# Winograd seven-product scheme in the two FFNs: T4 operand formed in the weight tile, and more block pairs per GEMM

A Trainium2 kernel in Tile, reviewed for correctness before it was run.

## The reference

~~~python
import jax, jax.numpy as jnp
from jax import lax
import numpy as np
D_MODEL = 2048
BATCH = 1
SEQ = 256
DEPTH = 1
CHUNK = 64
N_HEADS = 8
HEAD_DIM = 128
ATT_WIDTH = N_HEADS * HEAD_DIM
ROPE_THETA = 500000.0
ROT_DIM = HEAD_DIM // 4
IDX_HEADS = 16
IDX_DIM = 64
IDX_ROT_DIM = IDX_DIM // 4
TOPK_MAX = 256
Q_BLOCK = 128
SGU_LEN = 128
SGU_GROUPS = 8
SGU_GROUP_DIM = 128
SGU_WIDTH = SGU_GROUPS * SGU_GROUP_DIM
D_FF = 5632
EPS = 1e-6
IN_SIZES = [ATT_WIDTH, ATT_WIDTH, ATT_WIDTH,
            IDX_HEADS * IDX_DIM, IDX_DIM, IDX_HEADS,
            SGU_WIDTH, SGU_WIDTH,
            D_MODEL, D_MODEL]
IN_COLS = sum(IN_SIZES)
SPLIT_POINTS = [sum(IN_SIZES[:i + 1]) for i in range(len(IN_SIZES) - 1)]
kernel_name = "hybrid_dsa_gmlp_gated_macaron_block"
def rms_norm(t, g):
    tf = t.astype(jnp.float32)
    y = tf * lax.rsqrt(jnp.mean(tf * tf, axis=-1, keepdims=True) + EPS)
    return (y * g.astype(jnp.float32)).astype(t.dtype)
def rope_tables(positions, rot_dim):
    inv_freq = ROPE_THETA ** (-jnp.arange(0, rot_dim, 2, dtype=jnp.float32) / rot_dim)
    ang = positions.astype(jnp.float32)[..., None] * inv_freq
    return jnp.cos(ang), jnp.sin(ang)
def partial_rope(t, cos, sin):
    half = cos.shape[-1]
    cos = cos.astype(t.dtype)
    sin = sin.astype(t.dtype)
    x1 = t[..., :half]
    x2 = t[..., half:2 * half]
    return jnp.concatenate([x1 * cos - x2 * sin, x2 * cos + x1 * sin, t[..., 2 * half:]], axis=-1)
def swiglu(h, w_gate, w_up, w_down):
    return (jax.nn.silu(h @ w_gate) * (h @ w_up)) @ w_down
def dsa_attention(q, k, v, qi, ki, wi):
    b, s = q.shape[:2]
    topk = min(TOPK_MAX, s // 4)
    nb = s // Q_BLOCK
    key_chunk = jnp.arange(s) // CHUNK
    gather = jax.vmap(lambda t, i: t[i])
    def to_blocks(t):
        return jnp.swapaxes(t.reshape((b, nb, Q_BLOCK) + t.shape[2:]), 0, 1)
    def one_block(args):
        blk, qb, qib, wib = args
        q_chunk = (blk * Q_BLOCK + jnp.arange(Q_BLOCK)) // CHUNK
        admissible = key_chunk[None, :] <= q_chunk[:, None]
        dots = jnp.einsum('bqhd,bsd->bqhs', qib, ki)
        score = jnp.einsum('bqhs,bqh->bqs', jax.nn.relu(dots), wib).astype(jnp.float32)
        score = jnp.where(admissible[None], score, -jnp.inf)
        _, idx = lax.top_k(score, topk)
        valid = key_chunk[idx] <= q_chunk[None, :, None]
        kg = gather(k, idx)
        vg = gather(v, idx)
        logits = jnp.einsum('bqhd,bqkhd->bhqk', qb, kg).astype(jnp.float32) * (HEAD_DIM ** -0.5)
        logits = jnp.where(valid[:, None], logits, -jnp.inf)
        p = jax.nn.softmax(logits, axis=-1).astype(v.dtype)
        return jnp.einsum('bhqk,bqkhd->bqhd', p, vg)
    out = lax.map(one_block, (jnp.arange(nb), to_blocks(q), to_blocks(qi), to_blocks(wi)))
    return jnp.swapaxes(out, 0, 1).reshape(b, s, N_HEADS * HEAD_DIM)
def spatial_gating(u, v, g_v, w_s, b_s):
    b, s, _ = v.shape
    v = rms_norm(v, g_v)
    pos_chunk = jnp.arange(SGU_LEN) // CHUNK
    mask = pos_chunk[None, :] <= pos_chunk[:, None]
    w = jnp.where(mask[None], w_s, jnp.zeros_like(w_s))
    vb = v.reshape(b, s // SGU_LEN, SGU_LEN, SGU_GROUPS, SGU_GROUP_DIM)
    mixed = jnp.einsum('gts,bnsgc->bntgc', w, vb) + jnp.swapaxes(b_s, 0, 1)[:, :, None]
    return u * mixed.reshape(b, s, SGU_WIDTH)
def setup_inputs(seed: int = 0) -> dict:
    key = jax.random.key(seed)
    ks = jax.random.split(key, 24)
    f32 = jnp.float32
    def w(k, shape, fan_in):
        return jax.random.normal(k, shape, f32) * (fan_in ** -0.5)
    def gain(k, n):
        return 1.0 + 0.02 * jax.random.normal(k, (DEPTH, n), f32)
    x = jax.random.normal(ks[0], (BATCH, SEQ, D_MODEL), f32)
    offsets = jax.random.randint(ks[1], (BATCH, 1), 0, 100000, dtype=jnp.int32)
    positions = offsets + jnp.arange(SEQ, dtype=jnp.int32)[None, :]
    return {
        "x": x,
        "positions": positions,
        "norm_ffn1": gain(ks[2], D_MODEL),
        "ffn1_w_gate": w(ks[3], (DEPTH, D_MODEL, D_FF), D_MODEL),
        "ffn1_w_up": w(ks[4], (DEPTH, D_MODEL, D_FF), D_MODEL),
        "ffn1_w_down": w(ks[5], (DEPTH, D_FF, D_MODEL), D_FF),
        "norm_mix": gain(ks[6], D_MODEL),
        "w_in": w(ks[7], (DEPTH, D_MODEL, IN_COLS), D_MODEL),
        "q_norm": gain(ks[8], HEAD_DIM),
        "k_norm": gain(ks[9], HEAD_DIM),
        "idx_k_norm": gain(ks[10], IDX_DIM),
        "sgu_v_norm": gain(ks[11], SGU_WIDTH),
        "sgu_w_s": w(ks[12], (DEPTH, SGU_GROUPS, SGU_LEN, SGU_LEN), SGU_LEN),
        "sgu_b_s": 0.02 * jax.random.normal(ks[13], (DEPTH, SGU_GROUPS, SGU_LEN), f32),
        "w_up_attn": w(ks[14], (DEPTH, ATT_WIDTH, D_MODEL), ATT_WIDTH),
        "w_up_sgu": w(ks[15], (DEPTH, SGU_WIDTH, D_MODEL), SGU_WIDTH),
        "w_out": w(ks[16], (DEPTH, D_MODEL, D_MODEL), D_MODEL),
        "norm_ffn2": gain(ks[17], D_MODEL),
        "ffn2_w_gate": w(ks[18], (DEPTH, D_MODEL, D_FF), D_MODEL),
        "ffn2_w_up": w(ks[19], (DEPTH, D_MODEL, D_FF), D_MODEL),
        "ffn2_w_down": w(ks[20], (DEPTH, D_FF, D_MODEL), D_FF),
    }
def reference(x, positions, norm_ffn1, ffn1_w_gate, ffn1_w_up, ffn1_w_down, norm_mix, w_in,
              q_norm, k_norm, idx_k_norm, sgu_v_norm, sgu_w_s, sgu_b_s, w_up_attn, w_up_sgu,
              w_out, norm_ffn2, ffn2_w_gate, ffn2_w_up, ffn2_w_down):
    b, s, _ = x.shape
    cos_a, sin_a = rope_tables(positions, ROT_DIM)
    cos_i, sin_i = rope_tables(positions, IDX_ROT_DIM)
    idx_w_scale = (IDX_HEADS ** -0.5) * (IDX_DIM ** -0.5)
    for l in range(DEPTH):
        x = x + 0.5 * swiglu(rms_norm(x, norm_ffn1[l]), ffn1_w_gate[l], ffn1_w_up[l], ffn1_w_down[l])
        h = rms_norm(x, norm_mix[l])
        proj = h @ w_in[l]
        q, k, v, qi, ki, wi, u, vs, ga, gb = jnp.split(proj, SPLIT_POINTS, axis=-1)
        q = partial_rope(rms_norm(q.reshape(b, s, N_HEADS, HEAD_DIM), q_norm[l]),
                         cos_a[:, :, None], sin_a[:, :, None])
        k = partial_rope(rms_norm(k.reshape(b, s, N_HEADS, HEAD_DIM), k_norm[l]),
                         cos_a[:, :, None], sin_a[:, :, None])
        v = v.reshape(b, s, N_HEADS, HEAD_DIM)
        qi = partial_rope(qi.reshape(b, s, IDX_HEADS, IDX_DIM), cos_i[:, :, None], sin_i[:, :, None])
        ki = partial_rope(rms_norm(ki, idx_k_norm[l]), cos_i, sin_i)
        y_a = dsa_attention(q, k, v, qi, ki, wi * idx_w_scale)
        y_b = spatial_gating(jax.nn.gelu(u), jax.nn.gelu(vs), sgu_v_norm[l], sgu_w_s[l], sgu_b_s[l])
        merged = jax.nn.sigmoid(ga) * (y_a @ w_up_attn[l]) + jax.nn.sigmoid(gb) * (y_b @ w_up_sgu[l])
        x = x + merged @ w_out[l]
        x = x + 0.5 * swiglu(rms_norm(x, norm_ffn2[l]), ffn2_w_gate[l], ffn2_w_up[l], ffn2_w_down[l])
    return x
_drawn_inputs = setup_inputs
def setup_inputs(seed=0):
    import zlib
    import numpy as np
    out = dict(_drawn_inputs(seed))
    spreads = {}
    factors = {'norm_ffn1': 4.205,
     'norm_mix': 3.34,
     'q_norm': 8.0,
     'k_norm': 8.0,
     'idx_k_norm': 4.703,
     'sgu_v_norm': 8.0,
     'sgu_b_s': 8.0,
     'norm_ffn2': 7.484}
    for name, (base, spread) in spreads.items():
        noise = np.random.default_rng([zlib.crc32(name.encode()), seed]).standard_normal(out[name].shape)
        drawn = base * np.exp(spread * noise) if base else spread * noise
        out[name] = __import__('jax').numpy.asarray(drawn.astype(out[name].dtype))
    for name, factor in factors.items():
        out[name] = (out[name] * factor).astype(out[name].dtype)
    return out
~~~

## The kernel before

This version passed the check below.

Parts that the change does not touch are left out, as marked.

~~~python
import math
from collections import deque
from contextlib import ExitStack
from functools import partial
import numpy as np
import concourse.bass as bass
import concourse.tile as tile
from concourse import mybir
from concourse.masks import make_identity
from concourse._compat import with_exitstack
F32 = mybir.dt.float32
F32R = mybir.dt.float32r
I32 = mybir.dt.int32
U16 = mybir.dt.uint16
AF = mybir.ActivationFunctionType
ALU = mybir.AluOpType
AX = mybir.AxisListType
P = 128
S = 256
NT = S // P
D = 2048
KD = D // P
FF = 5632
KF = FF // P
H = 8
DH = 128
HI = 16
DI = 64
ATT = H * DH
CHUNK = 64
TOPK = 64
SGU = 1024
G = 8
EPS = 1e-6
NEG = -3.0e38
MARK = -3.4e38
PEN = -1.0e30
MAGIC = 1.5 * 2.0 ** 23
MAGIC_HI = 1.5 * 2.0 ** 35
C_Q, C_K, C_V, C_QI, C_U, C_VS, C_GA, C_GB = 0, 1024, 2048, 3072, 4176, 5200, 6224, 8272
QIK = HI * DI + DI + HI
# ... lines 42 to 55 left out
def block_kernel(ctx: ExitStack, tc: tile.TileContext, x, positions, norm_ffn1, ffn1_w_gate, ffn1_w_up,
# ... lines 57 to 59 left out
    const = ctx.enter_context(tc.tile_pool(name="const", bufs=1))
    act = ctx.enter_context(tc.tile_pool(name="act", bufs=1))
    wraw = ctx.enter_context(tc.tile_pool(name="wraw", bufs=3))
    wsp = ctx.enter_context(tc.tile_pool(name="wsp", bufs=4))
    tmp = ctx.enter_context(tc.tile_pool(name="tmp", bufs=8))
    small = ctx.enter_context(tc.tile_pool(name="small", bufs=4))
    psA = ctx.enter_context(tc.tile_pool(name="psA", bufs=6, space=bass.MemoryType.PSUM))
    psT = ctx.enter_context(tc.tile_pool(name="psT", bufs=2, space=bass.MemoryType.PSUM))
# ... lines 68 to 71 left out
    def ttile(shape=None):
        return tmp.tile(shape or [P, 512], F32, tag="t", name=uid("t"))
    def stile(n):
        return small.tile([P, n], F32, tag=f"s{n}", name=uid("s"))
    def bank(shape=None):
        return psA.tile(shape or [P, 512], F32, tag="acc", name=uid("acc"))
    def trbank(shape):
        return psT.tile(shape, F32, tag="tr", name=uid("tr"))
# ... lines 80 to 87 left out
    const.tile([P, 152], F32, name="pad")
    xres = act.tile([P, NT, D], F32, tag="xres", name="xres")
# ... lines 90 to 92 left out
    gT = const.tile([P, 3 * KD], F32, name="gT")
# ... lines 94 to 98 left out
    ident = const.tile([P, P], F32, name="ident")
    make_identity(nc, ident)
    ones = const.tile([P, P], F32, name="ones")
    nc.gpsimd.memset(ones, 1.0)
    mhalf = const.tile([P, 8], F32, name="mhalf")
    nc.gpsimd.memset(mhalf, -0.5)
    warm = const.tile([P, 8], F32, name="warm")
# ... lines 106 to 108 left out
        nc.tensor.transpose(tr[:, :KD], g, ident[:KD, :KD])
        nc.vector.tensor_copy(gT[:, i * KD:(i + 1) * KD], tr[:, :KD])
    rows = {}
    bT = const.tile([P, G], F32, name="bT")
    gq = const.tile([P, DH], F32, name="gq")
    gk = const.tile([P, DH], F32, name="gk")
    gki = const.tile([P, DI], F32, name="gki")
    def small_loads():
        rows["r"] = r = ttile([KD, 3, P])
        load_gain(nc.gpsimd, r[:, 0, :], norm_mix)
        load_gain(nc.gpsimd, r[:, 1, :], norm_ffn2)
        nc.gpsimd.dma_start(r[:G, 2, :], sgu_b_s[0])
        nc.gpsimd.dma_start(gq, q_norm.to_broadcast([P, DH]))
        nc.gpsimd.dma_start(gk, k_norm.to_broadcast([P, DH]))
        nc.gpsimd.dma_start(gki, idx_k_norm.to_broadcast([P, DI]))
    def small_turns():
        r = rows["r"]
        turn_gain(1, r[:, 0, :])
        turn_gain(2, r[:, 1, :])
        tr = trbank([P, 512])
        nc.tensor.transpose(tr[:, :G], r[:G, 2, :], ident[:G, :G])
        nc.vector.tensor_copy(bT, tr[:, :G])
    NF = 24
    cosA = const.tile([P, NT, 32], F32, name="cosA")
    sinA = const.tile([P, NT, 32], F32, name="sinA")
    cosI = const.tile([P, NT, 16], F32, name="cosI")
    sinI = const.tile([P, NT, 16], F32, name="sinI")
    def rope_tables():
        posi = small.tile([P, NT], I32, tag="posi", bufs=1, name="posi")
        nc.gpsimd.dma_start(posi, positions[0, :].rearrange("(t p) -> p t", p=P))
        posf = stile(2)
        nc.vector.tensor_copy(posf, posi)
        invf = small.tile([P, NF], F32, tag="invf", bufs=1, name="invf")
        for i, v in enumerate(inv_freq(32) + inv_freq(16)):
            nc.gpsimd.memset(invf[:, i:i + 1], v)
        W = NT * NF
        ang = small.tile([P, NT, NF], F32, tag="ang", bufs=1, name="ang")
        for t in range(NT):
            nc.vector.tensor_scalar(ang[:, t, :], invf, posf[:, t:t + 1], None, op0=ALU.mult)
        angr = small.tile([P, W], F32R, tag="angr", bufs=1, name="angr")
        av = ang.rearrange("p t f -> p (t f)")
        nc.vector.tensor_copy(angr, av)
        a2 = small.tile([P, 2, W], F32, tag="a2", bufs=1, name="a2")
        nc.vector.tensor_copy(a2[:, 0, :], angr.bitcast(F32))
        nc.vector.tensor_sub(a2[:, 1, :], av, angr.bitcast(F32))
        NP_ = 5
        pr = ttile([P, NP_, 2 * W])
        rn = ttile([P, NP_, 2 * W])
        for i, v in enumerate(inv_two_pi_pieces(NP_, 12)):
            nc.vector.tensor_scalar(pr[:, i, :], a2.rearrange("p h w -> p (h w)"), v, None, op0=ALU.mult)
        for m in (MAGIC_HI, MAGIC):
            nc.vector.tensor_scalar(rn, pr, m, m, op0=ALU.add, op1=ALU.subtract)
            nc.vector.tensor_sub(pr, pr, rn)
        fr = stile(W)
        nc.vector.tensor_reduce(fr, pr.rearrange("p k (h w) -> p w k h", h=2), AX.XY, ALU.add)
        fn = stile(W)
        nc.vector.tensor_scalar(fn, fr, MAGIC, MAGIC, op0=ALU.add, op1=ALU.subtract)
        nc.vector.tensor_sub(fr, fr, fn)
        two_pi = 2.0 * math.pi
        lim = 3.1415925
        sarg = stile(W)
        nc.vector.tensor_scalar(sarg, fr, two_pi, lim, op0=ALU.mult, op1=ALU.min)
        nc.vector.tensor_scalar(sarg, sarg, -lim, None, op0=ALU.max)
        sn = small.tile([P, NT, NF], F32, tag="sn", bufs=1, name="sn")
        nc.scalar.activation(sn.rearrange("p t f -> p (t f)"), sarg, AF.Sin)
        cf = stile(W)
        nc.vector.tensor_scalar(cf, fr, -1.0, None, op0=ALU.mult)
        nc.vector.tensor_tensor(cf, cf, fr, op=ALU.max)
        nc.vector.tensor_scalar(cf, cf, -1.0, 0.25, op0=ALU.mult, op1=ALU.add)
        nc.vector.tensor_scalar(cf, cf, two_pi, None, op0=ALU.mult)
        cs = small.tile([P, NT, NF], F32, tag="cs", bufs=1, name="cs")
        nc.scalar.activation(cs.rearrange("p t f -> p (t f)"), cf, AF.Sin)
        for ct, st, o, n in ((cosA, sinA, 0, 16), (cosI, sinI, 16, 8)):
            nc.vector.tensor_copy(ct[:, :, 0:n], cs[:, :, o:o + n])
            nc.vector.tensor_copy(ct[:, :, n:2 * n], cs[:, :, o:o + n])
            nc.vector.tensor_scalar(st[:, :, 0:n], sn[:, :, o:o + n], -1.0, None, op0=ALU.mult)
            nc.vector.tensor_copy(st[:, :, n:2 * n], sn[:, :, o:o + n])
    def split_to(hi, lo, src):
        nc.scalar.copy(hi, src)
        nc.vector.tensor_sub(lo, src, hi.bitcast(F32))
    def gemm(xh, xl, nk, load, widths, first=0, rate=1, lead=None, hook=None):
        ncol = sum(widths)
        kmax = 2048 // ncol
        banks = [[None] * len(widths) for _ in range(NT)]
        k0 = 0
        while k0 < nk:
            kg = min(1 if k0 < first else kmax, nk - k0)
            w = wraw.tile([P, 2048], F32, tag="w", name=uid("w"))
            wv = w[:, :kg * ncol].rearrange("p (k c) -> p k c", k=kg)
            load(k0, kg, wv)
            for kk in range(kg):
                k = k0 + kk
                offs = []
                o = 0
                for wd in widths:
                    offs.append(o)
                    o += wd
                parts = []
                cur = []
                for j, wd in enumerate(widths):
                    if cur and offs[j] + wd - offs[cur[0]] > 1024:
                        parts.append(cur)
                        cur = []
                    cur.append(j)
                parts.append(cur)
                hl = {}
                for part in parts:
                    a = offs[part[0]]
                    n = sum(widths[j] for j in part)
                    whi = wsp.tile([P, 1024], F32R, tag="wh", name=uid("wh"))
                    wlo = wsp.tile([P, 1024], F32R, tag="wl", name=uid("wl"))
                    with ExitStack() as order:
                        if lead is not None and k == 0:
                            for ins in lead:
                                order.enter_context(tc.issue_after(getattr(ins, "ins", ins)))
                        split_to(whi[:, :n], wlo[:, :n], wv[:, kk, a:a + n])
                    for j in part:
                        b = offs[j] - a
                        hl[j] = (whi[:, b:b + widths[j]], wlo[:, b:b + widths[j]])
                for t in range(NT):
                    sh = xh(k, t)
                    sl = xl(k, t)
                    for j, wd in enumerate(widths):
                        if k == 0:
                            banks[t][j] = bank()
                        o_ = banks[t][j][:, :wd]
                        whj, wlj = hl[j]
                        nc.tensor.matmul(o_, sh, whj, start=(k == 0), stop=False)
                        nc.tensor.matmul(o_, sl, whj, start=False, stop=False)
                        nc.tensor.matmul(o_, sh, wlj, start=False, stop=(k == nk - 1))
                if hook is not None:
                    hook(k)
                tick(rate)
            k0 += kg
        return banks
    def split_wide(src):
        n = src.shape[-1]
        whi = wsp.tile([P, 1024], F32R, tag="wh", name=uid("wh"))
        wlo = wsp.tile([P, 1024], F32R, tag="wl", name=uid("wl"))
        split_to(whi[:, :n], wlo[:, :n], src)
        return [(whi[:, o:o + 512], wlo[:, o:o + 512]) for o in range(0, n, 512)]
    def gemm_seven(new_T, xs, sums, nk, load, seven, early):
        acc = {}
        total = {}
        np_ = nk // 2
        for name in ("P1", "P5", "P6", "P7"):
            total[name] = len(seven)
        for name in ("P2", "P3", "P4"):
            total[name] = len(seven) + 2 * (np_ - len(seven))
        total["C22"] = 2 * (np_ - len(seven))
        done = {k: 0 for k in total}
        def product(name, st, w):
            (sh, sl), (wh, wl) = st, w
            if name not in acc:
                acc[name] = trbank([P, 512]) if name in ("P2", "P3") else bank()
            first = done[name] == 0
            done[name] += 1
            last = done[name] == total[name]
            nc.tensor.matmul(acc[name], sh, wh, start=first, stop=False)
            nc.tensor.matmul(acc[name], sl, wh, start=False, stop=False)
            nc.tensor.matmul(acc[name], sh, wl, start=False, stop=last)
        left = len(seven)
        wait = None
        for g in range(np_):
            w = wraw.tile([P, 2048], F32, tag="w", name=uid("w"))
            load(2 * g, 2, w.rearrange("p (k c) -> p k c", k=2))
            if g in seven:
                A11, A12, A22 = xs(2 * g, 0), xs(2 * g + 1, 0), xs(2 * g + 1, 1)
                S1, S2, S3, S4 = sums(g)
                T = new_T()
                B11, B12, B21, B22 = (w[:, i * 512:(i + 1) * 512] for i in range(4))
                nc.vector.tensor_sub(T[:, 0:512], B12, B11)
                nc.vector.tensor_sub(B12, B22, B12)
                nc.vector.tensor_add(T[:, 512:1024], B12, B11)
                b11, t3 = split_wide(w[:, 0:1024])
                product("P1", A11, b11)
                product("P7", S3, t3)
                t1, t2 = split_wide(T[:, 0:1024])
                product("P5", S1, t1)
                product("P6", S2, t2)
                nc.vector.tensor_sub(T[:, 1024:1536], B21, T[:, 512:1024])
                b21, b22 = split_wide(w[:, 1024:2048])
                product("P2", A12, b21)
                product("P3", S4, b22)
                t4, = split_wide(T[:, 1024:1536])
                product("P4", A22, t4)
                left -= 1
                if left == 0:
                    wait = 2
            else:
                for kk in range(2):
                    k = 2 * g + kk
                    B = split_wide(w[:, kk * 1024:(kk + 1) * 1024])
                    for t, names in enumerate((("P2", "P3"), ("P4", "C22"))):
                        for j, name in enumerate(names):
                            product(name, xs(k, t), B[j])
                    if wait is not None:
                        wait -= 1
                        if wait == 0:
                            pending.extendleft(reversed(early(acc["P1"], acc["P5"], acc["P6"], acc["P7"])))
                    tick()
        return [[acc["P2"], acc["P3"]], [acc["P4"], acc["C22"]]]
    def loader(wap, c0, ncol):
        def load(k0, kg, dst):
            nc.sync.dma_start(dst, wap[k0 * P:(k0 + kg) * P, c0:c0 + ncol].rearrange("(k p) c -> p k c", p=P))
        return load
    def turn(dst, src, join=None):
        n = src.shape[-1] // P
        planes = tmp.tile([P, 2, n * P], U16, tag="t", name=uid("pl"))
        nc.scalar.copy(planes, src.bitcast(U16).rearrange("p (c h) -> p h c", h=2))
        turned = tmp.tile([P, 2, n, P], U16, tag="t", name=uid("tu"))
        nc.sync.dma_start(turned.rearrange("p h j c -> p (h j) c"), planes.rearrange("p h c -> p (h c)"),
                          transpose=True)
        (join or nc.vector.tensor_copy)(dst.bitcast(U16).rearrange("p j (c h) -> p h j c", h=2), turned)
    def turn_split(hi, lo, src):
        full = ttile([P, 4, P])
        turn(full, src)
        split_to(hi, lo, full)
    def rsqrt_mean(dst, ss, n):
        w = dst.shape[-1]
        ms = stile(w)
        nc.vector.tensor_scalar(ms, ss, 1.0 / n, EPS, op0=ALU.mult, op1=ALU.add)
        nc.gpsimd.tensor_tensor(dst, ms, mhalf[:, :w], op=ALU.pow)
    class Normed:
        def __init__(self, gi, scale=False):
            self.scale = scale
            self.gi = gi
            self.h = act.tile([P, KD, S], F32R, tag="xTh", name=uid("xTh"))
            self.l = act.tile([P, KD, S], F32R, tag="xTl", name=uid("xTl"))
            self.ss = small.tile([P, NT, 4], F32, tag="ss", name=uid("ss"))
            self.rstd = small.tile([P, NT], F32, tag="rstd", name=uid("rstd"))
            self.pre = small.tile([P, NT], F32, tag="pre", bufs=2, name=uid("pre"))
            self.undo = small.tile([P, NT], F32, tag="undo", bufs=2, name=uid("undo"))
        def prescale(self, ss, n):
            rsqrt_mean(self.pre, ss, n)
            nc.vector.reciprocal(self.undo, self.pre)
        def scaled(self, kp):
            xs = ttile([P, NT, 256])
            for t in range(NT):
                nc.scalar.activation(xs[:, t, :], xres[:, t, kp * 256:(kp + 1) * 256], AF.Copy,
                                     scale=self.pre[:, t:t + 1])
            return xs
        def pair(self, kp):
            tr = trbank([P, 2, S])
            for j in range(2):
                k = kp * 2 + j
                for t in range(NT):
                    nc.tensor.transpose(tr[:, j, t * P:(t + 1) * P], xres[:, t, k * P:(k + 1) * P], ident)
            return self.split_pair(kp, tr)
        def split_pair(self, kp, tr):
            for j in range(2):
                k = kp * 2 + j
                gc = gT[:, self.gi * KD + k:self.gi * KD + k + 1]
                a = nc.scalar.activation(self.h[:, k, :], tr[:, j, :], AF.Copy, scale=gc)
                v = nc.vector.scalar_tensor_tensor(self.l[:, k, :], tr[:, j, :], gc, self.h[:, k, :].bitcast(F32),
                                               op0=ALU.mult, op1=ALU.subtract)
            return a, v
        def pair_turned(self, kp):
            planes = tmp.tile([P, 2, NT, 256], U16, tag="t", name=uid("pl"))
            turned = tmp.tile([P, 2, NT, 2, P], U16, tag="t", name=uid("tu"))
            full = ttile([P, 2, S])
            src = self.scaled(kp) if self.scale else xres[:, :, kp * 256:(kp + 1) * 256]
            nc.scalar.copy(planes, src.bitcast(U16).rearrange("p t (c h) -> p h t c", h=2))
            nc.sync.dma_start(turned.rearrange("p h t j c -> p (h t j) c"), planes.rearrange("p h t c -> p (h t c)"),
                              transpose=True)
            fv = full.bitcast(U16).rearrange("p j (t c h) -> p h t j c", t=NT, h=2)
            nc.vector.tensor_copy(fv[:, 0], turned[:, 0])
            nc.scalar.copy(fv[:, 1], turned[:, 1])
            self.split_pair(kp, full)
        def stages(self, c):
            out = [lambda: self.pair_turned(2 * c), lambda: self.pair_turned(2 * c + 1)]
            out.insert(0 if c == 0 else 2, lambda: self.squares(c))
            if c == 0 and self.scale:
                out.insert(1, lambda: self.prescale(self.ss[:, :, 0], 512))
            if c == 3:
                out.append(self.finish)
            return out
        def squares(self, c):
            for t in range(NT):
                sq = ttile()
                nc.scalar.activation(sq, xres[:, t, c * 512:(c + 1) * 512], AF.Square,
                                     accum_out=self.ss[:, t, c:c + 1])
        def finish(self):
            s2 = stile(2)
            nc.vector.tensor_reduce(s2, self.ss, AX.X, ALU.add)
            rsqrt_mean(self.rstd, s2, D)
            if self.scale:
                nc.vector.tensor_mul(self.rstd, self.rstd, self.undo)
        def spread(self):
            self.cols = const.tile([P, S], F32, name="cols")
            bk = trbank([P, S])
            for t in range(NT):
                d = ttile([P, P])
                nc.vector.tensor_scalar(d, ident, self.rstd[:, t:t + 1], None, op0=ALU.mult)
                nc.tensor.matmul(bk[:, t * P:(t + 1) * P], ones, d, start=True, stop=True)
            nc.vector.tensor_copy(self.cols, bk)
        def apply(self, kp):
            f = ttile([P, 2, S])
            hv, lv = self.h[:, 2 * kp:2 * kp + 2, :], self.l[:, 2 * kp:2 * kp + 2, :]
            nc.vector.tensor_add(f, hv.bitcast(F32), lv.bitcast(F32))
            nc.vector.tensor_mul(f, f, self.cols[:, None, :].to_broadcast([P, 2, S]))
            split_to(hv, lv, f)
            return f
        def xh(self, k, t):
            return self.h[:, k, t * P:(t + 1) * P]
        def xl(self, k, t):
            return self.l[:, k, t * P:(t + 1) * P]
    def block_sums(hi, lo, A11, A12, A21, A22):
        s_ = ttile([P, 4, P])
        nc.vector.tensor_add(s_[:, 0, :], A21, A22)
        nc.vector.tensor_sub(s_[:, 1, :], s_[:, 0, :], A11)
        nc.vector.tensor_sub(s_[:, 2, :], A11, A21)
        nc.vector.tensor_sub(s_[:, 3, :], A12, s_[:, 1, :])
        split_to(hi, lo, s_)
    XSEVEN = (0, 3)
    PARTS = ((0, 6, (4, 4)), (6, 5, (4, 2)))
    KP = 24
    def ffn(nrm, wg, wu, wd, after_chunk, first=0, lead=None, plain=1):
        with tc.tile_pool(name=uid("ffn"), bufs=1) as pool:
            def new_T():
                return pool.tile([P, 3 * 512], F32, tag="T", bufs=2, name=uid("T"))
            xSh = pool.tile([P, len(XSEVEN), 4, P], F32R, name=uid("xSh"))
            xSl = pool.tile([P, len(XSEVEN), 4, P], F32R, name=uid("xSl"))
            def x_sums(i, f=None):
                k = 2 * XSEVEN[i]
                if f is None:
                    f = ttile([P, 2, S])
                    nc.vector.tensor_add(f, nrm.h[:, k:k + 2, :].bitcast(F32), nrm.l[:, k:k + 2, :].bitcast(F32))
                block_sums(xSh[:, i], xSl[:, i], f[:, 0, 0:P], f[:, 1, 0:P], f[:, 0, P:S], f[:, 1, P:S])
            def xx(k, t):
                return nrm.xh(k, t), nrm.xl(k, t)
            def xsums(g):
                i = XSEVEN.index(g)
                return [(xSh[:, i, c, :], xSl[:, i, c, :]) for c in range(4)]
            def rescale(kp):
                f = nrm.apply(kp)
                if kp in XSEVEN:
                    x_sums(XSEVEN.index(kp), f)
            scale = [[nrm.rstd[:, t:t + 1] for t in range(NT)]]
            if nrm.scale:
                later(*[partial(x_sums, i) for i in range(len(XSEVEN))])
            for f0, nf, nseven in PARTS:
                last_part = f0 + nf == FF // 512
                hTh = pool.tile([P, KP, S], F32R, tag="hTh", name=uid("hTh"))
                hTl = pool.tile([P, KP, S], F32R, tag="hTl", name=uid("hTl"))
                ns = max(nseven)
                hSh = pool.tile([P, ns, 4, P], F32R, tag="hSh", name=uid("hSh"))
                hSl = pool.tile([P, ns, 4, P], F32R, tag="hSl", name=uid("hSl"))
                def turn_chunk(fi, t, hh, fulls, hTh=hTh, hTl=hTl):
                    full = ttile([P, 4, P])
                    turn(full, hh, nc.scalar.copy)
                    split_to(hTh[:, fi * 4:fi * 4 + 4, t * P:(t + 1) * P],
                             hTl[:, fi * 4:fi * 4 + 4, t * P:(t + 1) * P], full)
                    fulls[t] = full
                def sum_chunk(fi, fulls, hSh=hSh, hSl=hSl):
                    f, g = fulls[0], fulls[1]
                    block_sums(hSh[:, fi], hSl[:, fi], f[:, 0, :], f[:, 1, :], g[:, 0, :], g[:, 1, :])
                for fi in range(nf):
                    fc = f0 + fi
                    def load(k0, kg, dst, fc=fc):
                        for i, wap in enumerate((wg, wu)):
                            nc.sync.dma_start(dst[:, :, i * 512:(i + 1) * 512],
                                              wap[k0 * P:(k0 + kg) * P, fc * 512:(fc + 1) * 512].rearrange(
                                                  "(k p) c -> p k c", p=P))
                    fulls = {}
                    if fc < plain:
                        turning = fc == plain - 1 and not nrm.scale
                        behind = 6
                        def hook(k):
                            if k >= behind and (k - behind) % 2 == 1:
                                rescale((k - behind) // 2)
                        b = gemm(nrm.xh, nrm.xl, KD, load, [512, 512], first=first if fc == 0 else 0,
                                 lead=lead if fc == 0 else None, hook=hook if turning else None)
                        if fc == plain - 1:
                            flush()
                        if turning:
                            for kp in range((KD - behind) // 2, KD // 2):
                                rescale(kp)
                        for t in range(NT):
                            sg = ttile()
                            nc.scalar.activation(sg, b[t][0], AF.Silu, scale=nrm.rstd[:, t:t + 1])
                            hh = ttile()
                            nc.vector.scalar_tensor_tensor(hh, b[t][1], nrm.rstd[:, t:t + 1], sg,
                                                           op0=ALU.mult, op1=ALU.mult)
                            later(partial(turn_chunk, fi, t, hh, fulls))
                        if turning:
                            scale[0] = [1.0] * NT
                    else:
                        e = pool.tile([P, 4, 512], F32, tag="e", name=uid("e"))
                        def early(P1, P5, P6, P7, e=e):
                            q = {}
                            def one():
                                q["5"] = ttile()
                                nc.scalar.copy(e[:, 0, :], P1)
                                nc.scalar.copy(q["5"], P5)
                            def two():
                                nc.vector.tensor_add(e[:, 1, :], P6, e[:, 0, :])
                            def three():
                                nc.vector.tensor_add(e[:, 2, :], P7, e[:, 1, :])
                            def four():
                                nc.vector.tensor_add(e[:, 1:4:2, :], e[:, 1:3, :],
                                                     q["5"][:, None, :].to_broadcast([P, 2, 512]))
                            return [one, two, three, four]
                        b = gemm_seven(new_T, xx, xsums, KD, load, XSEVEN, early)
                        for t in range(NT):
                            sg = ttile()
                            nc.vector.tensor_add(sg, b[t][0], e[:, 2 * t, :])
                            nc.scalar.activation(sg, sg, AF.Silu, scale=scale[0][t])
                            hh = ttile()
                            nc.vector.tensor_add(hh, b[t][1], e[:, 2 * t + 1, :])
                            nc.vector.scalar_tensor_tensor(hh, hh, scale[0][t], sg, op0=ALU.mult, op1=ALU.mult)
                            later(partial(turn_chunk, fi, t, hh, fulls))
                    if fi < ns:
                        later(partial(sum_chunk, fi, fulls))
                def xs(k, t, hTh=hTh, hTl=hTl):
                    return hTh[:, k, t * P:(t + 1) * P], hTl[:, k, t * P:(t + 1) * P]
                def sums(g, hSh=hSh, hSl=hSl):
                    return [(hSh[:, g // 2, i, :], hSl[:, g // 2, i, :]) for i in range(4)]
                for half in range(2):
                    c0 = half * 1024
                    def early(P1, P5, P6, P7, c0=c0):
                        x0, x1 = xres[:, 0, c0:c0 + 512], xres[:, 0, c0 + 512:c0 + 1024]
                        both = xres[:, 1, c0:c0 + 1024].rearrange("p (j c) -> p j c", j=2)
                        right = xres[:, :, c0 + 512:c0 + 1024]
                        q = {}
                        def one():
                            q["1"], q["5"] = ttile(), ttile()
                            nc.scalar.activation(q["1"], P1, AF.Copy, scale=0.5)
                            nc.scalar.activation(q["5"], P5, AF.Copy, scale=0.5)
                            nc.vector.tensor_add(x0, q["1"], x0)
                        def two():
                            q["2"] = ttile()
                            nc.vector.scalar_tensor_tensor(q["2"], P6, 0.5, q["1"], op0=ALU.mult, op1=ALU.add)
                            nc.vector.tensor_add(x1, q["2"], x1)
                        def three():
                            q["3"] = ttile()
                            nc.vector.scalar_tensor_tensor(q["3"], P7, 0.5, q["2"], op0=ALU.mult, op1=ALU.add)
                        def four():
                            nc.vector.tensor_add(both, both, q["3"][:, None, :].to_broadcast([P, 2, 512]))
                        def five():
                            nc.vector.tensor_add(right, right, q["5"][:, None, :].to_broadcast([P, 2, 512]))
                        return [one, two, three, four, five]
                    b = gemm_seven(new_T, xs, sums, nf * 4, loader(wd[f0 * 512:(f0 + nf) * 512, :], c0, 1024),
                                   [2 * i for i in range(nseven[half])], early)
                    for t in range(NT):
                        for j in range(2):
                            xs_ = xres[:, t, (half * 2 + j) * 512:(half * 2 + j + 1) * 512]
                            nc.vector.scalar_tensor_tensor(xs_, b[t][j], 0.5, xs_, op0=ALU.mult, op1=ALU.add)
                            if last_part and (t == NT - 1 or after_chunk is to_out):
                                after_chunk(half * 2 + j, t)
    n1 = Normed(0)
    turn_gain(0, gain1)
    lead = n1.pair(0)
    def load_pair(kp):
        load_x(kp)
        n1.pair(kp)
    for kp in range(1, KD // 2):
        later(partial(load_pair, kp))
    for c in range(4):
        later(partial(n1.squares, c))
    later(n1.finish, n1.spread, small_loads, rope_tables)
    later(*[lambda: None] * 8, small_turns)
    nm = [None]
    def to_mix(c, t):
        if nm[0] is None:
            nm[0] = Normed(1)
        later(*nm[0].stages(c))
    def to_out(c, t):
        nc.sync.dma_start(out[0, t * P:(t + 1) * P, c * 512:(c + 1) * 512], xres[:, t, c * 512:(c + 1) * 512])
    ffn(n1, ffn1_w_gate[0], ffn1_w_up[0], ffn1_w_down[0], to_mix, first=2, lead=lead, plain=2)
    nm = nm[0]
    win = w_in[0]
    def mixer(pool, after_chunk):
        def mt(tag, shape, dt=F32, name="m"):
            return pool.tile(shape, dt, tag=tag, name=uid(name))
        def rs(t):
            return nm.rstd[:, t:t + 1]
        def rope(v, ct, st, nh, half):
            a = ttile([P, nh, 2 * half])
            b = ttile([P, nh, 2 * half])
            cb = ct[:, None, :].to_broadcast([P, nh, 2 * half])
            nc.vector.tensor_mul(a, v[:, :, 0:2 * half], cb)
            nc.vector.tensor_mul(b[:, :, 0:half], v[:, :, half:2 * half],
                                 st[:, None, 0:half].to_broadcast([P, nh, half]))
            nc.vector.tensor_mul(b[:, :, half:2 * half], v[:, :, 0:half],
                                 st[:, None, half:2 * half].to_broadcast([P, nh, half]))
            nc.vector.tensor_add(v[:, :, 0:2 * half], a, b)
        sgw = mt("J", [P, 2, G, P], name="sgw")
        gsg = sgw[:, 1, :, :].rearrange("p g s -> p (g s)")
        kih = pool.tile([P, 2, S], F32R, name="kih")
        kil = pool.tile([P, 2, S], F32R, name="kil")
        def sgu_weights(gh):
            wsraw = ttile([P, 4, P])
            nc.gpsimd.dma_start(wsraw, sgu_w_s[0, gh * 4:gh * 4 + 4].rearrange("g t s -> t g s"))
            nc.gpsimd.memset(wsraw[0:CHUNK, :, CHUNK:P], 0.0)
            turn(sgw[:, 0, gh * 4:gh * 4 + 4, :], wsraw.rearrange("p g s -> p (g s)"))
        raw = mt("A", [P, NT, 1152], name="qik")
        b = gemm(nm.xh, nm.xl, KD, loader(win, C_QI, QIK), [368, 368, 368])
        flush()
        for t in range(NT):
            for j in (2, 0, 1):
# ... lines 610 to 616 left out
        wis = small.tile([P, NT, HI], F32, tag="wis", bufs=1, name="wis")
        kks = {}
        def ki_norm(t):
# ... lines 620 to 626 left out
            kk = small.tile([P, 2, DI], F32, tag="kk", bufs=2, name=uid("kk"))
# ... lines 628 to 642 left out
        bias = [pool.tile([P, S], F32, name=uid("bias")) for _ in range(NT)]
# ... lines 644 to 857 left out
    with tc.tile_pool(name="mix", bufs=1) as pool:
        mixer(pool, to_ffn2)
    n2 = n2[0]
    ffn(n2, ffn2_w_gate[0], ffn2_w_up[0], ffn2_w_down[0], to_out)
_INS = ["x", "positions", "norm_ffn1", "ffn1_w_gate", "ffn1_w_up", "ffn1_w_down", "norm_mix", "w_in", "q_norm",
        "k_norm", "idx_k_norm", "sgu_v_norm", "sgu_w_s", "sgu_b_s", "w_up_attn", "w_up_sgu", "w_out", "norm_ffn2",
        "ffn2_w_gate", "ffn2_w_up", "ffn2_w_down"]
def kernel(**inputs):
# ... lines 866 to 870 left out
    for name in _INS:
        a = np.ascontiguousarray(inputs[name])
        arrays[f"in_{name}"] = a
        args.append(nc.dram_tensor(f"in_{name}", a.shape, mybir.dt.from_np(a.dtype), kind="ExternalInput").ap())
    args.append(nc.dram_tensor("out_0", (1, S, D), F32, kind="ExternalOutput").ap())
# ... lines 876 to 880 left out
~~~

## The change

Most FFN GEMMs replace some 2x2 block pairs by seven products instead of eight, which saves TensorE work. The change forms T4 = B21 - T2 in the weight tile itself once B21 and B22 have been split, so the scratch tile T shrinks from three 512-column blocks to two. The freed SBUF pays for a third set of activation block sums. The gate/up GEMMs that use the scheme then use it on pairs 0, 2 and 4, and the last down GEMM on three pairs instead of two.

~~~diff
--- before.py
+++ after.py
@@ -285,13 +285,13 @@
                 product("P7", S3, t3)
                 t1, t2 = split_wide(T[:, 0:1024])
                 product("P5", S1, t1)
                 product("P6", S2, t2)
-                nc.vector.tensor_sub(T[:, 1024:1536], B21, T[:, 512:1024])
                 b21, b22 = split_wide(w[:, 1024:2048])
                 product("P2", A12, b21)
                 product("P3", S4, b22)
-                t4, = split_wide(T[:, 1024:1536])
+                nc.vector.tensor_sub(B21, B21, T[:, 512:1024])
+                t4, = split_wide(B21)
                 product("P4", A22, t4)
                 left -= 1
                 if left == 0:
                     wait = 2
@@ -419,15 +419,15 @@
         nc.vector.tensor_sub(s_[:, 1, :], s_[:, 0, :], A11)
         nc.vector.tensor_sub(s_[:, 2, :], A11, A21)
         nc.vector.tensor_sub(s_[:, 3, :], A12, s_[:, 1, :])
         split_to(hi, lo, s_)
-    XSEVEN = (0, 3)
-    PARTS = ((0, 6, (4, 4)), (6, 5, (4, 2)))
+    XSEVEN = (0, 2, 4)
+    PARTS = ((0, 6, (4, 4)), (6, 5, (4, 3)))
     KP = 24
     def ffn(nrm, wg, wu, wd, after_chunk, first=0, lead=None, plain=1):
         with tc.tile_pool(name=uid("ffn"), bufs=1) as pool:
             def new_T():
-                return pool.tile([P, 3 * 512], F32, tag="T", bufs=2, name=uid("T"))
+                return pool.tile([P, 2 * 512], F32, tag="T", bufs=2, name=uid("T"))
             xSh = pool.tile([P, len(XSEVEN), 4, P], F32R, name=uid("xSh"))
             xSl = pool.tile([P, len(XSEVEN), 4, P], F32R, name=uid("xSl"))
             def x_sums(i, f=None):
                 k = 2 * XSEVEN[i]
~~~

## The check

The check is the build for the chip, then a run in the instruction-level simulator with its race detector on. The run must end, and the outputs must be finite and agree with the reference within bounds. The ways it can end:

A. it passes
B. a data race: two accesses to the same memory (SBUF, PSUM or DRAM) that nothing orders, a PSUM bank conflict among them
C. a semaphore race: a wait that different increments can meet, or an increment or clear that is not ordered with a wait and can change what the wait sees
D. deadlock or hang: instructions wait on each other for ever, whether the build finds the cycle, the simulator stops, or the run times out
E. NaN or inf turns up in an output or on the way
F. wrong values: finite, but they differ from the reference by more than the check allows
G. a read of memory that was never written or still holds another tile's data, or an access out of bounds
H. the build refuses the kernel: no space, an operand or instruction that the hardware rules do not allow, or a check of the builder such as low-precision accumulation
I. the chip stops the program with an error

## The review, before the run

**SBUF space.** This is the first place to look, because the kernel is nearly full. The named large tiles alone come to about 212 KiB per partition while an FFN pool is open.
- `xSh` and `xSl` grow from 2·4·128·4 = 4096 B to 6144 B each, so +4096 B together.
- `T` has `bufs=2` and shrinks from 6144 B to 4096 B per slot, so -4096 B.
- The net change is zero. `hSh`/`hSl` are sized by `ns = max(nseven)`, still 4 in both parts.

**In-place T4.** `split_wide(w[:, 1024:2048])` now comes before `tensor_sub(B21, B21, T[:, 512:1024])`.
- ScalarE (`hi`) and VectorE (`lo`) read the original B21 first. The overwrite follows in program order, and Tile orders the write after both reads.
- P2 reads the split copies in `wsp`, not `w`, so it still gets the unmodified B21.
- T2 in `T[:, 512:1024]` is not overwritten before that subtraction.
- Output and first input are the same address range; the existing `tensor_sub(B12, B22, B12)` also writes over one of its inputs.
- `split_wide(B21)` has n = 512 and returns one pair, so `t4, =` unpacks.
- Nothing addresses `T[:, 1024:1536]` any more.

**Slots.** `wsp` tiles are still made in the order b11/t3, t1/t2, b21/b22, t4, and consumed in that order. `w` is held slightly longer, but only within its own trip.

**Product counts.** With nk = 16, np_ = 8 and three seven-pairs:
- P1, P5, P6 and P7 get 3 products each.
- P2, P3 and P4 get 3 + 10 = 13.
- C22 gets 10.

`total` computes the same numbers, so `start` and `stop` fall correctly. Pair 1 is still plain, so banks are first used in the old order: six from `psA`, two from `psT`.

**Deferred work.** `tick()` runs only in plain pairs, so ticks fall from 12 to 10 per gate chunk. This is the least trusted place, because `e` must be complete before the epilogue reads it.
- The last seven-pair is g = 4. `wait` reaches zero on the second half of g = 5, and `early` goes to the front of `pending`.
- The ticks left are 1 + 2 + 2 = 5, for four closures, so `e` is finished.
- The definition of `tick` is not shown. The old final down GEMM (ten pairs, seven at 0, 2, 4, 6) already had exactly five ticks for five closures, immediately before `to_out`. Since that passed, one closure per tick is supported.
- Before `early` there are five ticks for at most two `turn_chunk` and one `sum_chunk`. Their `hh` and `full` tiles are therefore gone before `q["5"]` is taken, and the eight `tmp` slots suffice.
- The last down GEMM, half 1, has 7·2 = 14 ticks. FFN1 has six `to_mix` stages plus five `early` closures, 11 in all, so the mixer begins with the same queue as before.

**Filling the third sums slot.**
- In FFN1 `hook` runs `rescale(0..4)` at k = 7, 9, 11, 13, 15. `kp in XSEVEN` now matches 0, 2 and 4, so all three slots are written before chunk 2 reads them.
- `rescale(4)` rewrites k = 8, 9 at k = 15, after their matmuls were emitted.
- In FFN2 three `x_sums` closures are queued behind the norm stages and drained at latest by the `flush()` after the plain chunk.
- Each `x_sums` uses one or two `tmp` tiles and releases them.

**Down sums.** `nseven = (4, 3)` reads `hSh[:, g // 2]` for g = 0, 2, 4, which are fi = 0..2. All were written by `sum_chunk` during the gate chunks.

**Races and operands.** There are no manual semaphores and no new engine pairing. Both VectorE inputs start at partition 0. Shapes and dtypes match the earlier forms.

**Numerics.** The algebra is unchanged; only the share of Winograd pairs grows, from 2/8 to 3/8 in the gate/up GEMMs. The three-product hi/lo split keeps nearly fp32 accuracy, so the extra rounding is a few ulp. FFN1 feeds a hard top-64 choice, so a boundary swap is possible. It is unlikely, and with sharply peaked softmax a swapped boundary key seldom carries weight.

Chances: A 92%, B 1%, C 0.5%, D 2%, E 0.5%, F 2.5%, G 0.5%, H 0.9%, I 0.1%.
Forecast: A.

## The result

The version passed the check. It also gave the right result on a Trainium2 chip.

## Which parts matter

Each of these was run through the same check:

- the change without its part at lines 289 to 289 (from `nc.vector.tensor_sub(T[:, 1024:1536], B21, T[:, 512:1024])`) of the kernel before: was refused by the build ("IndexError: slice (Some(1024), Some(1536), None) for dimension 1 is out of range [0, 1024] for [128, 1024] /   line 878, in kernel: block_kernel(tc, *args) /   line 579, in block_kernel: ffn(n1, ffn1_w_gate[0], ffn1_w_up[0], ffn1_w_down[0], to_mix, first=2, lead=lead, plain=2)")
- the change without its part at lines 293 to 293 (from `t4, = split_wide(T[:, 1024:1536])`) of the kernel before: was refused by the build ("IndexError: slice (Some(1024), Some(1536), None) for dimension 1 is out of range [0, 1024] for [128, 1024] /   line 876, in kernel: block_kernel(tc, *args) /   line 577, in block_kernel: ffn(n1, ffn1_w_gate[0], ffn1_w_up[0], ffn1_w_down[0], to_mix, first=2, lead=lead, plain=2)")
- the change without its part at lines 429 to 429 (from `return pool.tile([P, 3 * 512], F32, tag="T", bufs=2, name=uid("T"))`) of the kernel before: was refused by the build ("ValueError: Not enough space for pool "ffn_10" with 96 kb per partition, max_allocated=0 in MemoryType.SB. There was 92.96875 kb per partition left /   Pool allocated at kernel.py:427 /   line 877, in kernel: block_kernel(tc, *args)")

## Why

**Space.** The three runs with a part left out show what binds the edits together. With `T` left at `3 * 512`, the build refused the FFN pool: "Not enough space for pool "ffn_10" with 96 kb per partition", with "92.96875 kb per partition left".

The tiles add up to that figure:
- `xSh` and `xSl` with three sets: 12 KiB.
- `hTh` and `hTl`: 48 KiB.
- `hSh` and `hSl`: 16 KiB.
- `e`: 8 KiB.
- Two old `T` slots: 12 KiB.

That makes 96 KiB. At `2 * 512` the two `T` slots take 8 KiB and the pool takes 92 KiB, which is what two sets with the old `T` took. Less than 1 KiB stays free, so the smaller `T` is what pays for the third sums set.

**No use of the lost block.** Leaving out either the removal of the old `tensor_sub` into `T[:, 1024:1536]` or the change of the `t4` split gave "slice (Some(1024), Some(1536), None) for dimension 1 is out of range [0, 1024]". A forgotten use of the third block therefore stops at the build and does not run as a stray access.

**The in-place operand.** P2 must see the original B21. `b21, b22 = split_wide(w[:, 1024:2048])` reads it on ScalarE and VectorE into `wsp` tiles. `nc.vector.tensor_sub(B21, B21, T[:, 512:1024])` comes later in the code, and Tile orders that write behind both reads. P2 multiplies the split copies, so the overwrite cannot reach it.

Putting the subtraction above that split would be legal and race-free, but P2 would multiply B21 - T2 and give finite wrong values (not run).

Output and first input are the same range, not shifted ones. The Trainium skill's page "VectorE: DVE Perf Modes" gives a two-tensor op no mode that reads one tensor through both ports, so that page's overlap hazard for single-source copies does not arise.

**Accumulation flags.** `total` is computed from `len(seven)`. For a gate/up GEMM with eight pairs and three in `seven`, P1, P5, P6 and P7 get 3 products, P2 to P4 get 3 + 10 = 13, and C22 gets 10. The calls match, so each group starts and stops once. A fixed count of two seven-pairs would have set some stops too early and left out others (not run).

**Deferred work.** The last seven-pair is g = 4. `early` is queued in the second half of g = 5, and 1 + 2 + 2 = 5 calls of `tick()` follow for four closures, so at one closure per call `e` is complete before the epilogue reads it.

With 5 as the last entry of `XSEVEN`, only three ticks would follow. At one closure per tick, `four` would come after the epilogue, which would read `e[:, 1, :]` without P5 and `e[:, 3, :]` before its write (not run).

**Filling the third set.** `rescale(kp)` tests `kp in XSEVEN`. In FFN1 the hook reaches kp 0 to 4 at k = 7, 9, 11, 13 and 15, so kp = 4 is filled during the plain chunk. The scaled path queues `len(XSEVEN)` closures. With `nseven = (4, 3)`, half 0 reads `hSh[:, g // 2]` for entries 0 to 3 as before and half 1 for entries 0 to 2, and `ns` is still 4.

**Not settled.** No run changes `XSEVEN` or `PARTS` alone, so the tick margin rests on counting and on the passing result. The body of `tick` is left out above. The result says the outputs are within bounds but not by how much, so the cost of the extra seven-product pairs in rounding is unknown.

## On a chip

A simulator pass by itself leaves open whether the chip's own rounding keeps the hard top-64 choice the same, and whether the real engines keep the ordering that the in-place write needs. Here the result states that the version also gave the right answer on a Trainium2 chip, which closes this for that run; the margin is not shown. This rests on the result and the code.

## The review in hindsight

The forecast was right. The deciding steps were the byte balance ("The net change is zero") and the order of split before overwrite ("The overwrite follows in program order, and Tile orders the write after both reads"). The run with the old `T` confirms the first exactly: 96 KiB asked, 92.96875 KiB left. The two index errors fit the note that "Nothing addresses `T[:, 1024:1536]` any more".

The review put least trust in the tick count. No run tests that place alone, but the arithmetic of five ticks for four closures holds when recounted.

One real slip: it calls the GEMM with ten pairs and seven at 0, 2, 4, 6 "the old final down GEMM". That is half 0 of the last part; the final one, half 1, had `nseven` 2. The evidence drawn from it still stands, since `to_out` follows half 0 too and would have sent out unfinished columns.

The space argument also gave a total of about 212 KiB with no limit to set it against. It was sound only because the change is neutral against a version that had passed.

## What to carry to other kernels

When a change pays for one buffer by shrinking another, add up the whole pool before and after, since a few KiB can decide the build: here 96 KiB was refused and 92 KiB fitted. Then search for every use of the removed columns; here each leftover use was an out-of-range slice that the build caught. When a result is moved into its own input's memory, check that every reader of the old value stands earlier in the code and that something orders the write behind it, as Tile does here, because the build's refusals shown here concern space and bounds, not which value was meant.
